# A change to a kernel

A Trainium2 kernel in raw Bass. Each change is traced through the code before it is run; then its result is given, and at the end why.

## The inputs

From the reference program:

~~~python
D_MODEL = 1024
BATCH = 1
SEQ = 256
DEPTH = 2
DEC_BATCH = 8
DEC_SEQ = 1
PAST_LEN = 2048
PAGE_SIZE = 128
N_HEADS = 16
HEAD_DIM = 64
WINDOWS = (128, 512, 2048)
DILATIONS = (1, 4, 16)
N_DGROUPS = 3
BAND = 128
N_BUCKETS = 32
MAX_DISTANCE = 2048
POOL_WINDOWS = (2, 4, 8, 16)
POOL_CH = D_MODEL // 4
POOL_STATE = max(POOL_WINDOWS) - 1
N_EGROUPS = 4
EXPERTS_PER_GROUP = 4
N_EXPERTS = N_EGROUPS * EXPERTS_PER_GROUP
TOP_K = 2
D_EXPERT = D_MODEL // 2
MOE_BLOCK = 1024
N_ATT = (DEPTH + 1) // 2
N_POOL = DEPTH // 2
RMS_EPS = 1e-6
NEG = -1e30
kernel_name = 'hybrid_dilated_pool_hmoe_step'
_drawn_inputs = setup_inputs
def setup_inputs(seed: int = 0) -> dict:
    key = jax.random.key(seed)
    ks = jax.random.split(key, 24)
    def nrm(k, shape, s=1.0):
        return s * jax.random.normal(k, shape, jnp.float32)
    def gain(k, shape):
        return 1.0 + 0.02 * jax.random.normal(k, shape, jnp.float32)
    qkv_cols = N_DGROUPS * 3 * N_HEADS * HEAD_DIM
    hd = N_HEADS * HEAD_DIM
    return {
        'x_prompt': nrm(ks[0], (BATCH, SEQ, D_MODEL)),
        'x_sample': nrm(ks[1], (DEC_BATCH, DEC_SEQ, D_MODEL)),
        'cache_kv_w128': nrm(ks[2], (N_ATT, DEC_BATCH, min(WINDOWS[0], PAST_LEN), 2, N_HEADS, HEAD_DIM)),
        'cache_kv_w512': nrm(ks[3], (N_ATT, DEC_BATCH, min(WINDOWS[1], PAST_LEN), 2, N_HEADS, HEAD_DIM)),
        'cache_kv_w2048': nrm(ks[4], (N_ATT, DEC_BATCH, min(WINDOWS[2], PAST_LEN), 2, N_HEADS, HEAD_DIM)),
        'state_pool': nrm(ks[5], (N_POOL, DEC_BATCH, POOL_STATE, D_MODEL)),
        'w_qkv': nrm(ks[6], (N_ATT, D_MODEL, qkv_cols), D_MODEL ** -0.5),
        'q_norm': gain(ks[7], (N_ATT, N_DGROUPS, HEAD_DIM)),
        'k_norm': gain(ks[8], (N_ATT, N_DGROUPS, HEAD_DIM)),
        'w_o': nrm(ks[9], (N_ATT, hd, D_MODEL), hd ** -0.5),
        'rel_bias': nrm(ks[10], (N_BUCKETS, N_DGROUPS * N_HEADS), 0.1),
        'attn_norm': gain(ks[11], (N_ATT, D_MODEL)),
        'pool_norm': gain(ks[12], (N_POOL, D_MODEL)),
        'pool_w': nrm(ks[13], (N_POOL, len(POOL_WINDOWS), POOL_CH, POOL_CH), POOL_CH ** -0.5),
        'pool_b': nrm(ks[14], (N_POOL, D_MODEL), 0.01),
        'pool_scale': gain(ks[15], (N_POOL, D_MODEL)),
        'ffn_norm': gain(ks[16], (DEPTH, D_MODEL)),
        'router_group_w': nrm(ks[17], (DEPTH, D_MODEL, N_EGROUPS), D_MODEL ** -0.5),
        'router_group_b': nrm(ks[18], (DEPTH, N_EGROUPS), 0.01),
        'router_expert_w': nrm(ks[19], (DEPTH, D_MODEL, N_EXPERTS), D_MODEL ** -0.5),
        'router_expert_b': nrm(ks[20], (DEPTH, N_EXPERTS), 0.01),
        'w_gate': nrm(ks[21], (DEPTH, N_EXPERTS, D_MODEL, D_EXPERT), D_MODEL ** -0.5),
        'w_up': nrm(ks[22], (DEPTH, N_EXPERTS, D_MODEL, D_EXPERT), D_MODEL ** -0.5),
        'w_down': nrm(ks[23], (DEPTH, N_EXPERTS, D_EXPERT, D_MODEL), D_EXPERT ** -0.5),
    }
def setup_inputs(seed=0):
    import zlib
    import numpy as np
    out = dict(_drawn_inputs(seed))
    spreads = {}
    factors = {'q_norm': 3.537,
     'k_norm': 3.595,
     'attn_norm': 2.818,
     'pool_b': 4.857,
     'pool_scale': 11.793,
     'router_expert_b': 19.989,
     'pool_norm': 2.909,
     'ffn_norm': 5.045,
     'router_group_b': 8.0}
    for name, (base, spread) in spreads.items():
        noise = np.random.default_rng([zlib.crc32(name.encode()), seed]).standard_normal(out[name].shape)
        drawn = base * np.exp(spread * noise) if base else spread * noise
        out[name] = __import__('jax').numpy.asarray(drawn.astype(out[name].dtype))
    for name, factor in factors.items():
        out[name] = (out[name] * factor).astype(out[name].dtype)
    return out
~~~

## The kernel

This version passes the check below. Parts that the changes do not touch are left out, as marked.

~~~python
from contextlib import ExitStack
import concourse.bass as bass
from concourse import mybir
ALU = mybir.AluOpType
ACT = mybir.ActivationFunctionType
F32 = mybir.dt.float32
I32 = mybir.dt.int32
AX_X = mybir.AxisListType.X
ds = bass.ds
P = 128
DILATIONS = (1, 4, 16)
WINDOWS = (128, 512, 2048)
POOL_WINDOWS = (2, 4, 8, 16)
NEG = -1e30
RMS_EPS = 1e-6
class Chain:
    def __init__(self, eng, sem):
        self.eng, self.sem, self.base, self.k, self.i, self.per = eng, sem, 0, 0, 0, 0
    def __call__(self, instruction):
        instruction.then_inc(self.sem, 1)
        self.k += 1
        self.eng.wait_ge(self.sem, self.i * self.per + (self.base + self.k))
    def enter(self, i, per, first=0):
        self.base += self.k - first * per
        self.k, self.i, self.per = 0, i, per
    def leave(self, end):
        assert self.k == self.per, (self.k, self.per)
        self.base += end * self.per
        self.k, self.i, self.per = 0, 0, 0
def build(nc, x_prompt, x_sample, cache_w128, cache_w512, cache_w2048, state_pool, w_qkv, q_norm,
# ... lines 31 to 34 left out
    _, SEQ, D = x_prompt.shape
    NS = x_sample.shape[0]
    T = SEQ + NS
    KT = D // P
    G = len(WINDOWS)
    NB, GH = rel_bias.shape
    H = GH // G
    HD = D // H
    PAIRS = H // 2
    BH = NS * H
    NE = w_gate.shape[1]
    FT = w_gate.shape[3] // P
    NG = router_group_w.shape[2]
    EPG = NE // NG
    NR = NG + NE
    LAYERS = w_gate.shape[0]
    STATE = state_pool.shape[2]
    BV = 3 * P
    CW = 512
    SLOT = KT * CW
    TPC = CW // P
    NZ = 3 * KT
    NQK = 2 * KT
    CHUNKS = G * NZ // TPC
    caches = (cache_w128, cache_w512, cache_w2048)
    kv_p, kv_s = (kv128_p, kv512_p, kv2048_p), (kv128_s, kv512_s, kv2048_s)
    HALF = NS // 2
    CAP = 64
    NP = NE // 2
    MAX_ROUNDS = LAYERS * NP * -(-T // CAP)
    assert SEQ == 2 * P and BH == P and KT * P == D and LAYERS == 2 and NZ // TPC == 6
    qkvs_dram = nc.dram_tensor("qkv_of_samples", [NS, 3, G, D], F32, kind="Internal").ap()
    bias_dram = nc.dram_tensor("bias_by_distance", [H, G, BV], F32, kind="Internal").ap()
    with ExitStack() as ctx:
        def sb(name, shape):
            return ctx.enter_context(nc.sbuf_tensor(name, shape, F32))
        def sem(name):
            return ctx.enter_context(nc.semaphore(name))
        ring_lo = sb("ring_lo", [P, 4 * SLOT])
        hT = sb("hT", [P, KT, T])
# ... lines 75 to 78 left out
        ident = sb("ident", [P, P])
# ... lines 80 to 82 left out
        NVEC = 6 * KT + 2 * G
        vec_rows = sb("vec_rows", [NVEC, P])
        vecs = sb("vecs", [P, NVEC])
        gains = sb("gains", [P, 2])
        bucket_s = sb("bucket_s", [NB, G, P + 1])
        tab = sb("tab", [NB + 1, GH])
        tabrep = sb("tabrep", [NB, G, NS, H])
        same_batch = sb("same_batch", [BH, NS])
        rank = sb("rank", [P, NE])
        wr = sb("wr", [P, LAYERS, KT, NR])
        brow = sb("brow", [1, LAYERS, NR])
        rstd = sb("rstd", [P, 2, T])
        small = sb("small", [P, 64])
        tri = sb("tri", [P, P])
        slot_no = sb("slot_no", [P, CAP])
        rounds_f = sb("rounds_f", [P, LAYERS, NP + 1])
        rounds_i = ctx.enter_context(nc.sbuf_tensor("rounds_i", [1, LAYERS * (NP + 1)], I32))
        same_head = sb("same_head", [BH, H])
        def slot(s):
            if s < 4:
                return ring_lo[:, s * SLOT:(s + 1) * SLOT]
            return region_a[:, (s - 4) * SLOT:(s - 3) * SLOT]
        qk = region_a[:, 0:G * 2 * KT * T].rearrange("p (g w k t) -> p g w k t", g=G, w=2, k=KT)
        v_tok = region_a[:, G * 2 * KT * T:].rearrange("p (b g c) -> p b g c", b=2, g=G)
        def cut(start, shape, region=scratch):
            n = 1
            for s in shape:
                n *= s
            assert start + n <= region.shape[1], (start, n)
            names = "abcd"[:len(shape)]
            v = region[:, start:start + n]
            if len(shape) > 1:
                v = v.rearrange(f"p ({' '.join(names)}) -> p {' '.join(names)}",
                                **{c: s for c, s in zip(names, shape)})
            return v
        x_tok = cut(0, (3, D))
        sq = cut(4352, (KT, T))
        bucket_p = cut(6528, (G, BV))
        bias_rows = cut(7680, (G, BV))
# ... lines 122 to 163 left out
        PAD = POOL_WINDOWS[-1]
# ... lines 165 to 174 left out
        bank = [ctx.enter_context(nc.psum_tensor(f"bank{n}", [P, 512], F32)) for n in range(8)]
        spread_bank = [bank[n] for n in (2, 3, 6, 7)]
        z_bank = [bank[n] for n in (0, 1, 6, 7)]
        x_landed, consts_landed, vecs_landed = sem("x_landed"), sem("consts_landed"), sem("vecs_landed")
        cache_copied = sem("cache_copied")
        ring_full = [sem(f"ring_full{n}") for n in range(6)]
        dve_own, pool_own = sem("dve_own"), sem("pool_own")
        setup_done, vecs_turned, bias_made = sem("setup_done"), sem("vecs_turned"), sem("bias_made")
        bias_copied, bias_stored = sem("bias_copied"), sem("bias_stored")
        x_turned, h_filled = sem("x_turned"), sem("h_filled")
        squares_ready, sums_ready = sem("squares_ready"), sem("sums_ready")
        root_ready, u_ready = sem("root_ready"), sem("u_ready")
        z_ready, zsq_ready, zsum_ready = sem("z_ready"), sem("zsq_ready"), sem("zsum_ready")
# ... lines 188 to 199 left out
        scores_ready, biased, exps_ready = sem("scores_ready"), sem("biased"), sem("exps_ready")
# ... lines 201 to 217 left out
        pool_turned, pool_tok_ready, pool_sent = sem("pool_turned"), sem("pool_tok_ready"), sem("pool_sent")
        y_turned, y_ready, y_sent = sem("y_turned"), sem("y_ready"), sem("y_sent")
        block = ctx.enter_context(nc.Block())
        ATTN_G, POOL_G, FFN_G, POOL_B, POOL_S = 0, KT, (2 * KT, 3 * KT), 4 * KT, 5 * KT
        QK_G = 6 * KT
        N_CONSTS = 11 + 2 * LAYERS
        SENT_PER_G = 4
        RING_KV = CHUNKS // 3
        RING_WO = RING_KV + 2
        qkv_chunks = w_qkv[0].rearrange("(k p) (c n) -> c p k n", p=P, n=CW)
# ... lines 228 to 230 left out
        expert_w = (w_gate.rearrange("l e (p k) f -> (l e) p k f", p=P),
                    w_up.rearrange("l e (p k) f -> (l e) p k f", p=P),
                    w_down.rearrange("l e (p k) f -> (l e) p k f", p=P))
        SLOTS = ((2, 3, 4), (5, 0, 1))
        FIRST_USES = (RING_WO + 1, RING_WO + 1, RING_WO, 0, 0, 0)
        def by_weight_row(v, n):
            return v.rearrange("t (p k) -> t k p", k=n)
        def norm_sums(pe, n):
            pe.wait_ge(squares_ready, n + 1)
            for k in range(KT):
                last = nc.tensor.matmul(bank[7][:, 0:T], ones[:], sq[:, k, :], start=(k == 0), stop=(k == KT - 1))
            last.then_inc(sums_ready, 1)
        def norm_root(act_e, n, h_done, count):
            act_e.wait_ge(h_done, count)
            nc.scalar.activation(sq[:, :, :], hT[:], ACT.Square).then_inc(squares_ready, 1)
            act_e.wait_ge(sums_ready, n + 1)
            nc.scalar.activation(rstd[:, 0, :], bank[7][:, 0:T], ACT.Sqrt, bias=epsc[:, 0:1], scale=1.0 / D).then_inc(root_ready, 1)
        def norm_apply(dve, chain, n, gain):
            dve.wait_ge(root_ready, n + 1)
            chain(nc.vector.reciprocal(rstd[:, 1, :], rstd[:, 0, :]))
            for k in range(KT):
                last = nc.vector.scalar_tensor_tensor(out=uT[:, k, :], in0=hT[:, k, :], scalar=vecs[:, gain + k:gain + k + 1],
                                                      in1=rstd[:, 1, :], op0=ALU.mult, op1=ALU.mult)
            last.then_inc(u_ready, 1)
        def all_rounds(eng, layer, one_round, pair_start=None, chain=None):
            eng.wait_ge(rounds_ready, layer + 1)
            with eng.Fori(0, NP) as p:
                first, end = (eng.value_load(rounds_i[0:1, ds(p + (layer * (NP + 1) + n), 1)], min_val=n, max_val=MAX_ROUNDS)
                              for n in range(2))
                if pair_start is not None:
                    chain.enter(p, 2)
                    pair_start(layer, p)
                with eng.Fori(first, end) as q:
                    one_round(q, p)
            if chain is not None:
                chain.leave(NP)
        @block.sync
        def _(sp):
            sp.dma_start(x_tok[:, 0:2, :], x_prompt[0].rearrange("(b p) c -> p b c", p=P)).then_inc(x_landed, 16)
            sp.dma_start(x_tok[0:NS, 2, :], x_sample[:, 0, :]).then_inc(x_landed, 16)
            PIECES = (1, 4, 16)
# ... lines 272 to 276 left out
            def move(g, b, n):
                views = []
                for v in moved[g]:
                    v = v[b] if isinstance(b, int) else v[ds(b, 1)].rearrange("a n x y -> (a n) x y")
                    views.append(v[n] if isinstance(n, int) else v[ds(n, 1)].rearrange("a x y -> (a x) y"))
                sp.dma_start(views[0], views[1]).then_inc(cache_copied, 16)
            N_PIECES = NS * sum(PIECES)
            IN_QKV = 10
            for c in range(3):
                sp.dma_start(slot(c).rearrange("p (k n) -> p k n", k=KT), qkv_chunks[c]).then_inc(ring_full[c], 16)
            sp.wait_ge(consts_landed, 16 * N_CONSTS)
            for b in range(5):
                move(0, b, 0)
            sp.wait_ge(bias_stored, 16)
            for b in range(5, NS):
                move(0, b, 0)
            for n in range(PIECES[1]):
                move(1, 0, n)
            with sp.Fori(1, CHUNKS // 3) as r:
                for c in range(3):
                    sp.wait_ge(z_ready, r * (3 * TPC) + (c - 2) * TPC)
                    sp.dma_start(slot(c).rearrange("p (k n) -> p k n", k=KT),
                                 qkv_chunks[ds(r * 3 + c, 1)].rearrange("a p k n -> p (a k) n")).then_inc(ring_full[c], 16)
                    for n in range(3 * c, 3 * c + 3 + c // 2):
                        move(2, r, n)
            def bias_load(h, b):
                sp.dma_start(bias_t[:, b], bass.AP(tensor=bias_dram.tensor, offset=h * (G * BV),
                                                   ap=[[1, P], [BV, G], [1, SEQ]])).then_inc(bias_landed[b], 16)
            for half in range(2):
                for g in range(G):
# ... lines 307 to 309 left out
                        sp.wait_ge(z_ready, G * NZ - (2 - g) * TPC)
                    sp.dma_start(slot(g).rearrange("p (b c) -> p b c", b=HALF), v_strided[g][half]).then_inc(ring_full[g], 16)
                    if half == 0 and g < 2:
                        move(2, 0, 13 + g)
                if not half:
                    sp.wait_ge(scored, G * NS)
                    sp.wait_ge(qk_new_landed, 16 * NS)
                    sp.wait_ge(v_new_landed, 16)
                    for b in range(4):
                        bias_load(b, b)
                for n in (range(0, 5) if half == 0 else range(5, 7)):
                    move(2, 0, n)
            for s in range(2):
                sp.wait_ge(pv_s_ready, G + s + 1)
                sp.dma_start(slot(s).rearrange("p (k n) -> p k n", k=KT // 2),
                             w_o[0].rearrange("(s k p) n -> s p k n", p=P, s=2)[s]).then_inc(ring_full[s], 16)
            sp.wait_ge(pv_s_ready, 2 * G)
            def expert(e, odd, what):
                s = SLOTS[odd][what]
                src = expert_w[what]
                src = src[e] if isinstance(e, int) else src[ds(e, 1)].rearrange("a p k f -> p (a k) f")
                sp.dma_start(slot(s).rearrange("p (k f) -> p k f", k=FT if what == 2 else KT), src).then_inc(ring_full[s], 16)
            expert(0, 0, 0)
            for n in range(7, 10):
                move(2, 0, n)
            with sp.Fori(1, H // 4) as r:
                for b in range(4):
                    sp.wait_ge(biased, r * 4 + b - 3)
                    bias_load(r * 4 + b, b)
                    move(2, 6, r * 4 + b - 4)
            for n in range(12, 16):
                move(2, 6, n)
            sp.wait_ge(biased, H)
            expert(0, 0, 1)
            sp.wait_ge(qk_staged, PAIRS)
            sp.wait_ge(v_staged, PAIRS)
            expert(0, 0, 2)
            expert(1, 1, 0)
            for n in range(PIECES[1]):
                move(1, 1, n)
            sp.wait_ge(wo_ready, KT)
            expert(1, 1, 1)
            expert(1, 1, 2)
            for n in range(10, 13):
                move(2, 0, n)
            for b in range(2, 7):
                for n in range(PIECES[1]):
                    move(1, b, n)
            def next_pair(r, rounds, moves):
                for what, used, per in ((0, gates_done, 1), (1, ups_done, 1), (2, y_half, 2)):
                    sp.wait_ge(used, rounds * per)
                    for odd in range(2):
                        expert(r * 2 + odd, odd, what)
                    for move_args in moves[what::3]:
                        move(*move_args)
            def rounds_at(layer, p):
                return sp.value_load(rounds_i[0:1, ds(p + layer * (NP + 1), 1)], min_val=1, max_val=MAX_ROUNDS)
            sp.wait_ge(rounds_ready, 1)
            with sp.Fori(1, NP + 1) as p:
                next_pair(p, rounds_at(0, p), [(2, 7, p - 1)])
            for b in range(1, 6):
                for n in range(IN_QKV, 16):
                    move(2, b, n)
            sp.wait_ge(rounds_ready, 2)
            with sp.Fori(1, NP) as p:
                next_pair(p + NP, rounds_at(1, p), [(2, 7, p + 7)])
            for n in range(PIECES[1]):
                move(1, 7, n)
            move(2, 0, 15)
            move(2, 7, 15)
            for b in range(3):
                sp.wait_ge(y_ready, 2 * (b + 1))
                if b < 2:
                    sp.dma_start(y_prompt[0, b * P:(b + 1) * P, :], y_tok[:, b, :]).then_inc(y_sent, 16)
                else:
                    sp.dma_start(y_sample[:, 0, :], y_tok[0:NS, b, :]).then_inc(y_sent, 16)
            sp.wait_ge(y_sent, 48)
            sp.wait_ge(cache_copied, 16 * N_PIECES)
        @block.gpsimd
        def _(pool):
            pool.dma_start(pool_s[0, :, 0:STATE - 1, :].rearrange("b s c -> b (s c)"),
                           state_pool[0, :, 1:STATE, :].rearrange("b s c -> b (s c)")).then_inc(tokens_sent, 16)
            for g in range(G):
                def load_k(b):
                    pool.dma_start(slot(3)[:, b % 4 * D:(b % 4 + 1) * D], k_strided[g][b]).then_inc(k_landed[b % 4], 16)
                def spread_q(b):
                    at = 32 * (b // 3 + 1)
                    if b % 2 == 0 and b <= 2:
                        pool.wait_ge(zn_kept, g * NQK + (NQK - 2 + b))
                    if b >= 1:
                        pool.wait_ge(q_spread, g * NS + b)
                    pool.wait_ge(bias_stored, 16)
                    nc.gpsimd.partition_broadcast(q_rep[b % 2][:, :], q_row[at:at + 1, b % 3, :], channels=P).then_inc(q_spread, 1)
# ... lines 403 to 440 left out
            def stage_qk(pair, u):
                one = ds(pair, 1)
                for blk in range(2):
                    nc.gpsimd.tensor_copy(q_st[:, u, :, blk * P:(blk + 1) * P][:, :, ::-1],
                                          qk[:, :, 0, one, blk * P:(blk + 1) * P].rearrange("p g a t -> p (g a) t"))
                nc.gpsimd.tensor_copy(k_st[:, u], qk[:, :, 1, one, 0:SEQ].rearrange("p g a t -> p (g a) t")).then_inc(qk_staged, 1)
            def stage_v(pair, u):
                nc.gpsimd.tensor_copy(v_st[:, u].rearrange("p b (g c) -> p b g c", g=G),
                                      v_tok[:, :, :, ds(pair * P, P)]).then_inc(v_staged, 1)
# ... lines 450 to 462 left out
            def carry(place):
                return nc.gpsimd.tensor_tensor(small[:, place:place + 1], epsc[:, 0:1], epsc[:, 0:1], ALU.add)
            def pair_start(layer, p):
                e = p * 2
                chain(nc.gpsimd.tensor_copy(pair_at[:, 0], position[:, :, ds(e, 2)]))
                chain(nc.gpsimd.tensor_copy(pair_at[:, 1], gates[:, :, ds(e, 2)]))
                carry(56)
# ... lines 470 to 482 left out
                nc.gpsimd.tensor_scalar(pair_at[:, 0], pair_at[:, 0], -float(CAP), None, ALU.add).then_inc(shifted, 1)
                pool.wait_ge(shifted, q + 1)
                carry(59)
            carry(55).then_inc(place_made, 1)
            for layer in range(LAYERS):
                all_rounds(pool, layer, one_round, pair_start, chain)
        @block.scalar
        def _(ac):
            dma = ac.dma_start
            dma(ident[:], c_ident).then_inc(consts_landed, 16)
            dma(bucket_p[0:NB + 1, :, :], c_bucket_prompt).then_inc(consts_landed, 16)
            dma(bucket_s[:], c_bucket_sample.rearrange("g n k -> n g k")).then_inc(consts_landed, 16)
            dma(tab[0:NB, :], rel_bias).then_inc(consts_landed, 16)
            dma(same_batch[:], c_same_batch).then_inc(consts_landed, 16)
            dma(rank[:], c_rank[:, 0:NE]).then_inc(consts_landed, 16)
            dma(slot_no[:], c_rank[:, NE:NE + CAP]).then_inc(consts_landed, 16)
            dma(same_head[:], c_rank[:, NE + CAP:]).then_inc(consts_landed, 16)
            dma(tri[:], c_tri).then_inc(consts_landed, 16)
            for at, v in ((ATTN_G, attn_norm[0]), (POOL_G, pool_norm[0]), (POOL_B, pool_b[0]), (POOL_S, pool_scale[0])):
                dma(vec_rows[at:at + KT, :], v.rearrange("(k p) -> k p", p=P)).then_inc(vecs_landed, 16)
            dma(vec_rows[FFN_G[0]:FFN_G[0] + 2 * KT, :], ffn_norm.rearrange("l (k p) -> (l k) p", p=P)).then_inc(vecs_landed, 16)
            for w, v in enumerate((q_norm, k_norm)):
                for g in range(G):
                    for t in range(2):
                        dma(vec_rows[QK_G + 2 * g + w:QK_G + 2 * g + w + 1, t * HD:(t + 1) * HD], v[0, g:g + 1, :]).then_inc(vecs_landed, 16)
            for layer in range(LAYERS):
                dma(wr[:, layer, :, 0:NG], router_group_w[layer].rearrange("(k p) g -> p k g", p=P)).then_inc(consts_landed, 16)
                dma(wr[:, layer, :, NG:], router_expert_w[layer].rearrange("(k p) g -> p k g", p=P)).then_inc(consts_landed, 16)
            dma(brow[:, :, 0:NG], router_group_b.rearrange("(a l) g -> a l g", a=1)).then_inc(consts_landed, 16)
            dma(brow[:, :, NG:], router_expert_b.rearrange("(a l) g -> a l g", a=1)).then_inc(consts_landed, 16)
            ac.wait_ge(setup_done, 1)
            norm_root(ac, 0, h_filled, KT)
            ac.wait_ge(bias_copied, 1)
            dma(bias_dram.rearrange("h g d -> h g d"), bias_rows[0:H, :, :]).then_inc(bias_stored, 16)
            ac.wait_ge(bias_stored, 16)
            with ac.Fori(0, G) as g:
                for s in range(NZ + 4):
                    if s < NQK:
# ... lines 521 to 541 left out
                            nc.scalar.activation(v_tok[:, :, ds(g, 1), at].rearrange("p b a c -> p (b a) c"),
                                                 src[:, 0:2 * P].rearrange("p (b c) -> p b c", b=2), ACT.Copy)
                        nc.scalar.activation(qkv_s[0:NS, what, at], src[0:NS, 2 * P:3 * P], ACT.Copy).then_inc(z_stored, 1)
            ac.wait_ge(rows_sent, 16 * G)
            ac.wait_ge(q_sent, 16 * G)
            ac.wait_ge(scored, G * NS)
            ac.wait_ge(zn_kept, G * NQK)
# ... lines 549 to 608 left out
                def one_round(q, p):
                    ac.wait_ge(gathered, q * 2 + 2)
                    nc.scalar.activation(u_rows[:, D // 2:], bank[1][:, :], ACT.Copy).then_inc(rows_act, 1)
                    ac.wait_ge(slots_turned, q * 2 + 2)
                    nc.scalar.activation(u_slots[:, KT // 2:, :], bank[5].rearrange("p (k n) -> p k n", n=P), ACT.Copy).then_inc(slots_act, 1)
                    ac.wait_ge(place_made, q + 2)
                    nc.scalar.activation(place, bank[6][:, 0:T], ACT.Copy).then_inc(place_ready, 1)
                    ac.wait_ge(gates_done, q + 1)
                    nc.scalar.activation(silu, bank[2][:, :], ACT.Silu).then_inc(silu_ready, 1)
                    for a in range(2):
                        ac.wait_ge(y_half, q * 2 + (a + 1))
                        nc.scalar.activation(y_pair[:, a * 512:(a + 1) * 512], bank[4 + a][:, :], ACT.Copy).then_inc(y_copied, 1)
# ... lines 621 to 623 left out
        def _(dve):
# ... lines 625 to 631 left out
                for b in range(2):
                    last = vec.memset(blockones[a * HD:(a + 1) * HD, b * HD:(b + 1) * HD], float(a == b))
            last.then_inc(setup_done, 1)
            dve.wait_ge(vecs_turned, 1)
            chain(vec.tensor_copy(vecs[:], bank[7][:, 0:NVEC]))
            for g in range(G):
                c = QK_G + 2 * g
                last = vec.tensor_scalar(vecs[:, c:c + 1], vecs[:, c:c + 1], float(HD) ** -0.5, None, ALU.mult)
            chain(last)
            for k in range(KT):
                dve.wait_ge(x_turned, k + 1)
                vec.tensor_copy(hT[:, k, :], bank[k % 4][:, 0:T]).then_inc(h_filled, 1)
            dve.wait_ge(bias_made, 1)
            for g in range(G):
                last = vec.tensor_copy(bias_rows[0:H, g, :], bank[4 + g][0:H, 0:BV])
            last.then_inc(bias_copied, 1)
            dve.wait_ge(consts_landed, 16 * N_CONSTS)
            for g in range(G):
                chain(vec.tensor_copy(tabrep[:, g, :, :], tab[0:NB, g * H:(g + 1) * H].rearrange("p (a h) -> p a h", a=1).to_broadcast([NB, NS, H])))
            norm_apply(dve, chain, 0, ATTN_G)
            with dve.Fori(0, G) as g:
                chain.enter(g, NQK + 1 + NS)
                chain(vec.tensor_copy(gains[:], vecs[:, ds(g * 2 + QK_G, 2)]))
# ... lines 655 to 676 left out
                dve.wait_ge(zn_kept, g * NQK + NQK)
            chain.leave(G)
            dve.wait_ge(tokens_sent, 16 * SENT_PER_G * G + 16)
            vec.memset(p_masked, 0.0)
            dve.wait_ge(qk_new_landed, 16 * NS)
            chain(vec.tensor_tensor(qk_prod, qk_new[:, 0], qk_new[:, 1], ALU.mult))
            chain(vec.tensor_reduce(out=small[:, 32:32 + G], in_=qk_prod, axis=AX_X, op=ALU.add))
# ... lines 684 to 745 left out
            def wide(v, n):
                return v.to_broadcast([P, 3, n])
# ... lines 748 to 772 left out
                def first_of_largest(src, top, out):
                    chain(vec.tensor_reduce(out=top, in_=src, axis=AX_X, op=ALU.max))
                    chain(vec.tensor_tensor(out, src, wide(top, NE), ALU.is_equal))
                    chain(vec.tensor_tensor(out, out, rk.to_broadcast([P, 3, NE]), ALU.mult))
                    chain(vec.tensor_reduce(out=r[3][:, :, 0:1], in_=out, axis=AX_X, op=ALU.max))
                    chain(vec.tensor_tensor(out, out, wide(r[3][:, :, 0:1], NE), ALU.is_equal))
# ... lines 779 to 820 left out
            def experts(layer):
                dve.wait_ge(rounds_ready, layer + 1)
                all_rounds(dve, layer, one_round)
                vec.memset(small[:, 62:63], 0.0).then_inc(layer_added, 1)
# ... lines 825 to 864 left out
        @block.tensor
        def _(pe):
            mm = nc.tensor.matmul
            pe.wait_ge(consts_landed, 16 * N_CONSTS)
            pe.wait_ge(setup_done, 1)
            pe.wait_ge(vecs_landed, 16 * (5 + 4 * G))
            nc.tensor.transpose(bank[7][:, 0:NVEC], vec_rows[:], ident[0:NVEC, 0:NVEC]).then_inc(vecs_turned, 1)
            pe.wait_ge(x_landed, 32)
            for k in range(KT):
                if k >= 4:
                    pe.wait_ge(h_filled, k - 3)
                for b in range(2):
                    nc.tensor.transpose(bank[k % 4][:, b * P:(b + 1) * P], x_tok[:, b, k * P:(k + 1) * P], ident[:])
                nc.tensor.transpose(bank[k % 4][:, SEQ:T], x_tok[0:NS, 2, k * P:(k + 1) * P], ident[0:NS, 0:NS]).then_inc(x_turned, 1)
            for g in range(G):
                last = mm(bank[4 + g][0:H, 0:BV], tab[:, g * H:(g + 1) * H], bucket_p[0:NB + 1, g, :], start=True, stop=True)
            last.then_inc(bias_made, 1)
            norm_sums(pe, 0)
            pe.wait_ge(u_ready, 1)
            pe.wait_ge(bias_copied, 1)
            with pe.Fori(0, G) as g:
                for s in range(NZ + 3):
                    if s < NZ:
# ... lines 888 to 894 left out
                        for k in range(KT):
                            last = mm(z_bank[s % 4][:, 0:T], w[:, k, at:at + P], uT[:, k, :], start=(k == 0), stop=(k == KT - 1))
                        last.then_inc(z_ready, 1)
                    if 1 <= s <= NQK:
                        n = s - 1
                        pe.wait_ge(zsq_ready, g * NQK + (n + 1))
                        if n >= 2:
# ... lines 902 to 912 left out
                        nc.tensor.transpose(dst[0:NS, 2 * P:3 * P], zn[:, n % 4, SEQ:T], ident[:]).then_inc(z_turned, 1)
                pe.wait_ge(z_stored, g * NZ + NZ)
            pe.wait_ge(scored, G * NS)
            for g in range(G):
                at = g * (P + 1)
                mm(bank[0][:, at:at + P + 1], tabrep[:, g, :, :].rearrange("p b h -> p (b h)"), bucket_s[:, g, :], start=True, stop=False)
                last = mm(bank[0][:, at:at + P], s_keys[:, g, :], ident[:], start=False, stop=True)
# ... lines 920 to 1001 left out
            def router(layer, n_norm):
# ... lines 1003 to 1013 left out
                        last = nc.tensor.transpose(bank[2 * b + k // 4][0:n, k % 4 * P:(k % 4 + 1) * P], uT[:, k, b * P:b * P + n], ident[:])
                        if k % 4 == 3:
                            last.then_inc(u_turned, 1)
                pe.wait_ge(chosen_ready, layer + 1)
                sizes = (P, P, NS)
                for b in range(3):
                    out = bank[6][0:sizes[b], 64 + b * NE:64 + (b + 1) * NE]
# ... lines 1021 to 1031 left out
                def weights_there(s):
                    pe.wait_ge(ring_full[s], p * 16 + 16 * (layer * NP + FIRST_USES[s] + 1))
# ... lines 1034 to 1052 left out
                def both_experts(out, lhs, w, k_tiles, columns):
                    for e in range(2):
                        weights_there(SLOTS[e][w])
                    for k in range(k_tiles):
                        for e in range(2):
                            rows = slice(e * CAP, (e + 1) * CAP)
                            last = mm(out[rows, :], lhs[:, k, rows], weights[e][w][:, k, columns], start=(k == 0), stop=(k == k_tiles - 1))
                    return last
# ... lines 1061 to 1076 left out
            def experts(layer):
                all_rounds(pe, layer, lambda q, p: one_round(q, p, layer))
# ... lines 1079 to 1109 left out
def constants():
# ... lines 1111 to 1114 left out
    def bucket(dist):
        df = np.maximum(dist, exact).astype(np.float32)
        large = exact + (np.log(df / np.float32(exact)) / np.float32(math.log(max_distance / exact))
                         * np.float32(n_buckets - exact)).astype(np.int32)
        return np.where(dist < exact, dist, np.minimum(large, n_buckets - 1))
# ... lines 1120 to 1130 left out
    rank = np.tile(np.concatenate([16 - np.arange(16), np.arange(64)]).astype(np.float32), (P, 1))
    rank = np.concatenate([rank, np.tile(np.eye(16, dtype=np.float32), (ns, 1))], 1)
# ... lines 1133 to 1141 left out
_INS = ['x_prompt', 'x_sample', 'cache_kv_w128', 'cache_kv_w512', 'cache_kv_w2048', 'state_pool', 'w_qkv', 'q_norm',
        'k_norm', 'w_o', 'rel_bias', 'attn_norm', 'pool_norm', 'pool_w', 'pool_b', 'pool_scale', 'ffn_norm',
        'router_group_w', 'router_group_b', 'router_expert_w', 'router_expert_b', 'w_gate', 'w_up', 'w_down']
_OUTS = [(1, 256, 1024), (8, 1, 1024), (1, 1, 128, 2, 16, 64), (1, 1, 256, 2, 16, 64), (1, 1, 256, 2, 16, 64),
         (1, 1, 15, 1024), (1, 8, 128, 2, 16, 64), (1, 8, 512, 2, 16, 64), (1, 8, 2048, 2, 16, 64), (1, 8, 15, 1024)]
def kernel(**inputs):
# ... lines 1148 to 1154 left out
    for name, a in given:
        arrays[f"in_{name}_dram"] = a
        args.append(nc.dram_tensor(f"in_{name}_dram", a.shape, _mybir.dt.from_np(a.dtype), kind="ExternalInput").ap())
    for i, shape in enumerate(_OUTS):
        args.append(nc.dram_tensor(f"out_{i}_dram", shape, _mybir.dt.float32, kind="ExternalOutput").ap())
# ... lines 1160 to 1163 left out
~~~

## The check

Each version is built for the chip and then run in the instruction-level simulator with its race detector on. The run must end, and the outputs must be finite and agree with the reference within bounds. A version can fail by a data race, a semaphore race, a deadlock, NaN or inf, wrong values, a read of memory that it has not written, or a refusal by the build. The simulator fills memory that was never written with NaN and refuses most reads of bytes that still belong to an earlier tile.

## Change 1, to the kernel above

~~~diff
--- before.py
+++ after.py
@@ -175,7 +175,9 @@
         bank = [ctx.enter_context(nc.psum_tensor(f"bank{n}", [P, 512], F32)) for n in range(8)]
         spread_bank = [bank[n] for n in (2, 3, 6, 7)]
         z_bank = [bank[n] for n in (0, 1, 6, 7)]
-        x_landed, consts_landed, vecs_landed = sem("x_landed"), sem("consts_landed"), sem("vecs_landed")
+        x_landed, ident_landed, vecs_landed = sem("x_landed"), sem("ident_landed"), sem("vecs_landed")
+        tri_landed = sem("tri_landed")
+        bias_parts_landed, consts_landed = sem("bias_parts_landed"), sem("consts_landed")
         cache_copied = sem("cache_copied")
         ring_full = [sem(f"ring_full{n}") for n in range(6)]
         dve_own, pool_own = sem("dve_own"), sem("pool_own")
@@ -218,9 +220,12 @@
         pool_turned, pool_tok_ready, pool_sent = sem("pool_turned"), sem("pool_tok_ready"), sem("pool_sent")
         y_turned, y_ready, y_sent = sem("y_turned"), sem("y_ready"), sem("y_sent")
         block = ctx.enter_context(nc.Block())
+        BIAS_BANK = (4, 5, 6)
+        COPIES = {"first_chunks": 7, "chunk": (3, 3, 3), "sample_half": (5, 2), "heads_end": 2, "router_0": 20,
+                  "pair": (((1, 0, 0), (1, 0, 1)), ((1, 0, 0), (1, 0, 1))), "pool": 24}
         ATTN_G, POOL_G, FFN_G, POOL_B, POOL_S = 0, KT, (2 * KT, 3 * KT), 4 * KT, 5 * KT
         QK_G = 6 * KT
-        N_CONSTS = 11 + 2 * LAYERS
+        N_CONSTS = 7 + 2 * LAYERS
         SENT_PER_G = 4
         RING_KV = CHUNKS // 3
         RING_WO = RING_KV + 2
@@ -280,25 +285,22 @@
                     v = v[b] if isinstance(b, int) else v[ds(b, 1)].rearrange("a n x y -> (a n) x y")
                     views.append(v[n] if isinstance(n, int) else v[ds(n, 1)].rearrange("a x y -> (a x) y"))
                 sp.dma_start(views[0], views[1]).then_inc(cache_copied, 16)
-            N_PIECES = NS * sum(PIECES)
-            IN_QKV = 10
+            pieces = [(g, b, n) for g in range(G) for b in range(NS) for n in range(PIECES[g])]
+            moves_begun = []
+            def move_next(count):
+                for g, b, n in pieces[len(moves_begun):len(moves_begun) + count]:
+                    move(g, b, n)
+                    moves_begun.append((g, b, n))
             for c in range(3):
                 sp.dma_start(slot(c).rearrange("p (k n) -> p k n", k=KT), qkv_chunks[c]).then_inc(ring_full[c], 16)
-            sp.wait_ge(consts_landed, 16 * N_CONSTS)
-            for b in range(5):
-                move(0, b, 0)
+            sp.wait_ge(bias_parts_landed, 32)
+            move_next(5)
             sp.wait_ge(bias_stored, 16)
-            for b in range(5, NS):
-                move(0, b, 0)
-            for n in range(PIECES[1]):
-                move(1, 0, n)
-            with sp.Fori(1, CHUNKS // 3) as r:
-                for c in range(3):
-                    sp.wait_ge(z_ready, r * (3 * TPC) + (c - 2) * TPC)
-                    sp.dma_start(slot(c).rearrange("p (k n) -> p k n", k=KT),
-                                 qkv_chunks[ds(r * 3 + c, 1)].rearrange("a p k n -> p (a k) n")).then_inc(ring_full[c], 16)
-                    for n in range(3 * c, 3 * c + 3 + c // 2):
-                        move(2, r, n)
+            move_next(COPIES["first_chunks"])
+            for c in range(3, CHUNKS):
+                sp.wait_ge(z_ready, (c - 2) * TPC)
+                sp.dma_start(slot(c % 3).rearrange("p (k n) -> p k n", k=KT), qkv_chunks[c]).then_inc(ring_full[c % 3], 16)
+                move_next(COPIES["chunk"][c % 3])
             def bias_load(h, b):
                 sp.dma_start(bias_t[:, b], bass.AP(tensor=bias_dram.tensor, offset=h * (G * BV),
                                                    ap=[[1, P], [BV, G], [1, SEQ]])).then_inc(bias_landed[b], 16)
@@ -310,15 +312,14 @@
                         sp.wait_ge(z_ready, G * NZ - (2 - g) * TPC)
                     sp.dma_start(slot(g).rearrange("p (b c) -> p b c", b=HALF), v_strided[g][half]).then_inc(ring_full[g], 16)
                     if half == 0 and g < 2:
-                        move(2, 0, 13 + g)
+                        move_next(1)
                 if not half:
                     sp.wait_ge(scored, G * NS)
                     sp.wait_ge(qk_new_landed, 16 * NS)
                     sp.wait_ge(v_new_landed, 16)
                     for b in range(4):
                         bias_load(b, b)
-                for n in (range(0, 5) if half == 0 else range(5, 7)):
-                    move(2, 0, n)
+                move_next(COPIES["sample_half"][half])
             for s in range(2):
                 sp.wait_ge(pv_s_ready, G + s + 1)
                 sp.dma_start(slot(s).rearrange("p (k n) -> p k n", k=KT // 2),
@@ -326,57 +327,42 @@
             sp.wait_ge(pv_s_ready, 2 * G)
             def expert(e, odd, what):
                 s = SLOTS[odd][what]
-                src = expert_w[what]
-                src = src[e] if isinstance(e, int) else src[ds(e, 1)].rearrange("a p k f -> p (a k) f")
-                sp.dma_start(slot(s).rearrange("p (k f) -> p k f", k=FT if what == 2 else KT), src).then_inc(ring_full[s], 16)
+                sp.dma_start(slot(s).rearrange("p (k f) -> p k f", k=FT if what == 2 else KT), expert_w[what][e]).then_inc(ring_full[s], 16)
             expert(0, 0, 0)
-            for n in range(7, 10):
-                move(2, 0, n)
-            with sp.Fori(1, H // 4) as r:
-                for b in range(4):
-                    sp.wait_ge(biased, r * 4 + b - 3)
-                    bias_load(r * 4 + b, b)
-                    move(2, 6, r * 4 + b - 4)
-            for n in range(12, 16):
-                move(2, 6, n)
+            move_next(3)
+            for h in range(4, H):
+                sp.wait_ge(biased, h - 3)
+                bias_load(h, h % 4)
+                move_next(1)
+            move_next(COPIES["heads_end"])
             sp.wait_ge(biased, H)
             expert(0, 0, 1)
             sp.wait_ge(qk_staged, PAIRS)
             sp.wait_ge(v_staged, PAIRS)
             expert(0, 0, 2)
             expert(1, 1, 0)
-            for n in range(PIECES[1]):
-                move(1, 1, n)
+            move_next(4)
             sp.wait_ge(wo_ready, KT)
             expert(1, 1, 1)
             expert(1, 1, 2)
-            for n in range(10, 13):
-                move(2, 0, n)
-            for b in range(2, 7):
-                for n in range(PIECES[1]):
-                    move(1, b, n)
-            def next_pair(r, rounds, moves):
+            move_next(COPIES["router_0"])
+            def next_pair(pair, rounds, copies):
                 for what, used, per in ((0, gates_done, 1), (1, ups_done, 1), (2, y_half, 2)):
                     sp.wait_ge(used, rounds * per)
                     for odd in range(2):
-                        expert(r * 2 + odd, odd, what)
-                    for move_args in moves[what::3]:
-                        move(*move_args)
+                        expert(pair * 2 + odd, odd, what)
+                    move_next(copies[what])
             def rounds_at(layer, p):
-                return sp.value_load(rounds_i[0:1, ds(p + layer * (NP + 1), 1)], min_val=1, max_val=MAX_ROUNDS)
+                at = layer * (NP + 1) + p
+                return sp.value_load(rounds_i[0:1, at:at + 1], min_val=1, max_val=MAX_ROUNDS)
             sp.wait_ge(rounds_ready, 1)
-            with sp.Fori(1, NP + 1) as p:
-                next_pair(p, rounds_at(0, p), [(2, 7, p - 1)])
-            for b in range(1, 6):
-                for n in range(IN_QKV, 16):
-                    move(2, b, n)
+            for p in range(1, NP + 1):
+                next_pair(p, rounds_at(0, p), COPIES["pair"][0][p % 2])
+            move_next(COPIES["pool"])
             sp.wait_ge(rounds_ready, 2)
-            with sp.Fori(1, NP) as p:
-                next_pair(p + NP, rounds_at(1, p), [(2, 7, p + 7)])
-            for n in range(PIECES[1]):
-                move(1, 7, n)
-            move(2, 0, 15)
-            move(2, 7, 15)
+            for p in range(1, NP):
+                next_pair(p + NP, rounds_at(1, p), COPIES["pair"][1][p % 2])
+            move_next(len(pieces) - len(moves_begun))
             for b in range(3):
                 sp.wait_ge(y_ready, 2 * (b + 1))
                 if b < 2:
@@ -384,11 +370,12 @@
                 else:
                     sp.dma_start(y_sample[:, 0, :], y_tok[0:NS, b, :]).then_inc(y_sent, 16)
             sp.wait_ge(y_sent, 48)
-            sp.wait_ge(cache_copied, 16 * N_PIECES)
+            sp.wait_ge(cache_copied, 16 * len(moves_begun))
         @block.gpsimd
         def _(pool):
             pool.dma_start(pool_s[0, :, 0:STATE - 1, :].rearrange("b s c -> b (s c)"),
                            state_pool[0, :, 1:STATE, :].rearrange("b s c -> b (s c)")).then_inc(tokens_sent, 16)
+            pool.dma_start(tri[:], c_tri).then_inc(tri_landed, 16)
             for g in range(G):
                 def load_k(b):
                     pool.dma_start(slot(3)[:, b % 4 * D:(b % 4 + 1) * D], k_strided[g][b]).then_inc(k_landed[b % 4], 16)
@@ -483,21 +470,14 @@
                 nc.gpsimd.tensor_scalar(pair_at[:, 0], pair_at[:, 0], -float(CAP), None, ALU.add).then_inc(shifted, 1)
                 pool.wait_ge(shifted, q + 1)
                 carry(59)
+            pool.wait_ge(consts_landed, 16 * N_CONSTS)
             carry(55).then_inc(place_made, 1)
             for layer in range(LAYERS):
                 all_rounds(pool, layer, one_round, pair_start, chain)
         @block.scalar
         def _(ac):
             dma = ac.dma_start
-            dma(ident[:], c_ident).then_inc(consts_landed, 16)
-            dma(bucket_p[0:NB + 1, :, :], c_bucket_prompt).then_inc(consts_landed, 16)
-            dma(bucket_s[:], c_bucket_sample.rearrange("g n k -> n g k")).then_inc(consts_landed, 16)
-            dma(tab[0:NB, :], rel_bias).then_inc(consts_landed, 16)
-            dma(same_batch[:], c_same_batch).then_inc(consts_landed, 16)
-            dma(rank[:], c_rank[:, 0:NE]).then_inc(consts_landed, 16)
-            dma(slot_no[:], c_rank[:, NE:NE + CAP]).then_inc(consts_landed, 16)
-            dma(same_head[:], c_rank[:, NE + CAP:]).then_inc(consts_landed, 16)
-            dma(tri[:], c_tri).then_inc(consts_landed, 16)
+            dma(ident[:], c_ident).then_inc(ident_landed, 16)
             for at, v in ((ATTN_G, attn_norm[0]), (POOL_G, pool_norm[0]), (POOL_B, pool_b[0]), (POOL_S, pool_scale[0])):
                 dma(vec_rows[at:at + KT, :], v.rearrange("(k p) -> k p", p=P)).then_inc(vecs_landed, 16)
             dma(vec_rows[FFN_G[0]:FFN_G[0] + 2 * KT, :], ffn_norm.rearrange("l (k p) -> (l k) p", p=P)).then_inc(vecs_landed, 16)
@@ -505,15 +485,19 @@
                 for g in range(G):
                     for t in range(2):
                         dma(vec_rows[QK_G + 2 * g + w:QK_G + 2 * g + w + 1, t * HD:(t + 1) * HD], v[0, g:g + 1, :]).then_inc(vecs_landed, 16)
-            for layer in range(LAYERS):
-                dma(wr[:, layer, :, 0:NG], router_group_w[layer].rearrange("(k p) g -> p k g", p=P)).then_inc(consts_landed, 16)
-                dma(wr[:, layer, :, NG:], router_expert_w[layer].rearrange("(k p) g -> p k g", p=P)).then_inc(consts_landed, 16)
-            dma(brow[:, :, 0:NG], router_group_b.rearrange("(a l) g -> a l g", a=1)).then_inc(consts_landed, 16)
-            dma(brow[:, :, NG:], router_expert_b.rearrange("(a l) g -> a l g", a=1)).then_inc(consts_landed, 16)
+            dma(bucket_p[0:NB + 1, :, :], c_bucket_prompt).then_inc(bias_parts_landed, 16)
+            dma(tab[0:NB, :], rel_bias).then_inc(bias_parts_landed, 16)
             ac.wait_ge(setup_done, 1)
             norm_root(ac, 0, h_filled, KT)
             ac.wait_ge(bias_copied, 1)
             dma(bias_dram.rearrange("h g d -> h g d"), bias_rows[0:H, :, :]).then_inc(bias_stored, 16)
+            dma(bucket_s[:], c_bucket_sample.rearrange("g n k -> n g k")).then_inc(consts_landed, 16)
+            dma(same_batch[:], c_same_batch).then_inc(consts_landed, 16)
+            dma(rank[:], c_rank[:, 0:NE]).then_inc(consts_landed, 16)
+            dma(slot_no[:], c_rank[:, NE:NE + CAP]).then_inc(consts_landed, 16)
+            dma(same_head[:], c_rank[:, NE + CAP:]).then_inc(consts_landed, 16)
+            dma(brow[:, :, 0:NG], router_group_b.rearrange("(a l) g -> a l g", a=1)).then_inc(consts_landed, 16)
+            dma(brow[:, :, NG:], router_expert_b.rearrange("(a l) g -> a l g", a=1)).then_inc(consts_landed, 16)
             ac.wait_ge(bias_stored, 16)
             with ac.Fori(0, G) as g:
                 for s in range(NZ + 4):
@@ -542,6 +526,9 @@
                             nc.scalar.activation(v_tok[:, :, ds(g, 1), at].rearrange("p b a c -> p (b a) c"),
                                                  src[:, 0:2 * P].rearrange("p (b c) -> p b c", b=2), ACT.Copy)
                         nc.scalar.activation(qkv_s[0:NS, what, at], src[0:NS, 2 * P:3 * P], ACT.Copy).then_inc(z_stored, 1)
+            for layer in range(LAYERS):
+                dma(wr[:, layer, :, 0:NG], router_group_w[layer].rearrange("(k p) g -> p k g", p=P)).then_inc(consts_landed, 16)
+                dma(wr[:, layer, :, NG:], router_expert_w[layer].rearrange("(k p) g -> p k g", p=P)).then_inc(consts_landed, 16)
             ac.wait_ge(rows_sent, 16 * G)
             ac.wait_ge(q_sent, 16 * G)
             ac.wait_ge(scored, G * NS)
@@ -632,23 +619,22 @@
                 for b in range(2):
                     last = vec.memset(blockones[a * HD:(a + 1) * HD, b * HD:(b + 1) * HD], float(a == b))
             last.then_inc(setup_done, 1)
+            for k in range(KT):
+                dve.wait_ge(x_turned, k + 1)
+                vec.tensor_copy(hT[:, k, :], bank[k % 4][:, 0:T]).then_inc(h_filled, 1)
             dve.wait_ge(vecs_turned, 1)
-            chain(vec.tensor_copy(vecs[:], bank[7][:, 0:NVEC]))
+            chain(vec.tensor_copy(vecs[:], bank[5][:, 0:NVEC]))
             for g in range(G):
                 c = QK_G + 2 * g
                 last = vec.tensor_scalar(vecs[:, c:c + 1], vecs[:, c:c + 1], float(HD) ** -0.5, None, ALU.mult)
             chain(last)
-            for k in range(KT):
-                dve.wait_ge(x_turned, k + 1)
-                vec.tensor_copy(hT[:, k, :], bank[k % 4][:, 0:T]).then_inc(h_filled, 1)
+            norm_apply(dve, chain, 0, ATTN_G)
             dve.wait_ge(bias_made, 1)
             for g in range(G):
-                last = vec.tensor_copy(bias_rows[0:H, g, :], bank[4 + g][0:H, 0:BV])
+                last = vec.tensor_copy(bias_rows[0:H, g, :], bank[BIAS_BANK[g]][0:H, 0:BV])
             last.then_inc(bias_copied, 1)
-            dve.wait_ge(consts_landed, 16 * N_CONSTS)
             for g in range(G):
                 chain(vec.tensor_copy(tabrep[:, g, :, :], tab[0:NB, g * H:(g + 1) * H].rearrange("p (a h) -> p a h", a=1).to_broadcast([NB, NS, H])))
-            norm_apply(dve, chain, 0, ATTN_G)
             with dve.Fori(0, G) as g:
                 chain.enter(g, NQK + 1 + NS)
                 chain(vec.tensor_copy(gains[:], vecs[:, ds(g * 2 + QK_G, 2)]))
@@ -677,6 +663,7 @@
                 dve.wait_ge(zn_kept, g * NQK + NQK)
             chain.leave(G)
             dve.wait_ge(tokens_sent, 16 * SENT_PER_G * G + 16)
+            dve.wait_ge(consts_landed, 16 * N_CONSTS)
             vec.memset(p_masked, 0.0)
             dve.wait_ge(qk_new_landed, 16 * NS)
             chain(vec.tensor_tensor(qk_prod, qk_new[:, 0], qk_new[:, 1], ALU.mult))
@@ -865,10 +852,8 @@
         @block.tensor
         def _(pe):
             mm = nc.tensor.matmul
-            pe.wait_ge(consts_landed, 16 * N_CONSTS)
+            pe.wait_ge(ident_landed, 16)
             pe.wait_ge(setup_done, 1)
-            pe.wait_ge(vecs_landed, 16 * (5 + 4 * G))
-            nc.tensor.transpose(bank[7][:, 0:NVEC], vec_rows[:], ident[0:NVEC, 0:NVEC]).then_inc(vecs_turned, 1)
             pe.wait_ge(x_landed, 32)
             for k in range(KT):
                 if k >= 4:
@@ -876,10 +861,14 @@
                 for b in range(2):
                     nc.tensor.transpose(bank[k % 4][:, b * P:(b + 1) * P], x_tok[:, b, k * P:(k + 1) * P], ident[:])
                 nc.tensor.transpose(bank[k % 4][:, SEQ:T], x_tok[0:NS, 2, k * P:(k + 1) * P], ident[0:NS, 0:NS]).then_inc(x_turned, 1)
+            pe.wait_ge(vecs_landed, 16 * (5 + 4 * G))
+            nc.tensor.transpose(bank[5][:, 0:NVEC], vec_rows[:], ident[0:NVEC, 0:NVEC]).then_inc(vecs_turned, 1)
+            norm_sums(pe, 0)
+            pe.wait_ge(bias_parts_landed, 32)
+            pe.wait_ge(root_ready, 1)
             for g in range(G):
-                last = mm(bank[4 + g][0:H, 0:BV], tab[:, g * H:(g + 1) * H], bucket_p[0:NB + 1, g, :], start=True, stop=True)
+                last = mm(bank[BIAS_BANK[g]][0:H, 0:BV], tab[:, g * H:(g + 1) * H], bucket_p[0:NB + 1, g, :], start=True, stop=True)
             last.then_inc(bias_made, 1)
-            norm_sums(pe, 0)
             pe.wait_ge(u_ready, 1)
             pe.wait_ge(bias_copied, 1)
             with pe.Fori(0, G) as g:
@@ -913,6 +902,7 @@
                         nc.tensor.transpose(dst[0:NS, 2 * P:3 * P], zn[:, n % 4, SEQ:T], ident[:]).then_inc(z_turned, 1)
                 pe.wait_ge(z_stored, g * NZ + NZ)
             pe.wait_ge(scored, G * NS)
+            pe.wait_ge(consts_landed, 16 * N_CONSTS)
             for g in range(G):
                 at = g * (P + 1)
                 mm(bank[0][:, at:at + P + 1], tabrep[:, g, :, :].rearrange("p b h -> p (b h)"), bucket_s[:, g, :], start=True, stop=False)
@@ -1014,6 +1004,7 @@
                         last = nc.tensor.transpose(bank[2 * b + k // 4][0:n, k % 4 * P:(k % 4 + 1) * P], uT[:, k, b * P:b * P + n], ident[:])
                         if k % 4 == 3:
                             last.then_inc(u_turned, 1)
+                pe.wait_ge(tri_landed, 16)
                 pe.wait_ge(chosen_ready, layer + 1)
                 sizes = (P, P, NS)
                 for b in range(3):
~~~

### Trace

1. The hunks, in order.
- New semaphores: `ident_landed`, `tri_landed`, `bias_parts_landed`.
- `BIAS_BANK = (4, 5, 6)`, a `COPIES` table, `N_CONSTS` 15 → 11.
- SP: `move_next` over `pieces`; first wait is `bias_parts_landed >= 32`; the chunk `Fori` is unrolled (`z_ready`, `ring_full`).
- SP: sample-half moves through `move_next`.
- SP: head and pair loops unrolled, static `value_load`, final `cache_copied` wait.
- Pool: `tri` DMA on `tri_landed`; `consts_landed` wait before `carry(55)`.
- ACT: `ident` on its own semaphore; `bucket_p` and `tab` on `bias_parts_landed`; seven constants after the bias store; four `wr` DMAs after the z loop.
- DVE: `hT` copies first; `vecs` read from `bank[5]` instead of `bank[7]`; `norm_apply` ahead of the bias copies; `consts_landed` wait moved behind the z loop.
- PE: the `vec_rows` transpose goes to `bank[5]`, after the x transposes; `norm_sums` ahead of the bias matmuls, which wait on `bias_parts_landed` and `root_ready`; later waits on `consts_landed` and `tri_landed`.

2. Counts. `consts_landed` receives `bucket_s`, `same_batch`, `rank`, `slot_no`, `same_head` and two `brow` (7), plus four `wr`: 11 = 7 + 2·2, total 176. Pool, DVE and PE each wait for 176. `bias_parts_landed` receives 2 × 16, and SP and PE wait for 32. `vecs_landed` receives 4 + 1 + 12 = 17 DMAs against `16 * (5 + 4 * G)` = 272. `ident_landed` and `tri_landed` have one DMA and a wait of 16 each. The Trainium skill, DMA: Bandwidth & Descriptors, says only the full count means that all data landed; each of these waits is at the full count.

3. Moves. `pieces` holds 8 · 21 = 168 entries. Running sum: 5 + 7 = 12; chunks 3..17, 15 × 3 → 57; +2 +5 +2 → 66; +3 +12 +2 → 83; +4 +20 → 107. Layer 0 pairs p = 1..8 alternate 2 and 1, giving 12 → 119; +24 → 143. Layer 1 pairs p = 1..7 give 4·2 + 3·1 = 11 → 154. The last call moves 14. Each piece is issued once, and the final wait is 16 · 168 = 2688, the old value.

4. Unrolled waits. Chunks: old `r * 12 + (c - 2) * 4`, new `(c - 2) * 4` on the global index. Chunk 3 waits for 4 (old 12 − 8), chunk 10 for 32 (old 36 − 4), chunk 17 for 60 (old 60). Heads: h = 4 waits for `biased >= 1`, h = 15 for 12, buffer `h % 4`; both match `r * 4 + b - 3`. `rounds_at` reads columns 1..8 and 10..16, the same as `p + layer * 9`. SP's program now holds 15 `value_load`s instead of 2 inside loops; the Trainium skill does not say how many registers a sequencer has, so that point stays open and carries no finding.

5. Can the new order block? PE: x transposes need `h_filled`, which DVE now produces first. `norm_sums` needs `squares_ready`, from ACT after `h_filled >= 8`. The bias matmuls need `root_ready >= 1`, from ACT after `sums_ready`. DVE passes `vecs_turned`, `root_ready`, then `bias_made`; PE raises `bias_made` without any DVE step beyond `h_filled`. `consts_landed` reaches 176 only after ACT leaves the z loop. The waits of DVE and PE sit after their own z loops, and PE's follows `scored`, whose producer lines are left out. ACT issues the `wr` DMAs before its waits on `rows_sent`, `q_sent` and `scored`. No cycle appears in the printed lines.

6. `bank[7]` and `bank[0..3]`. `bank[7]` no longer holds the vectors; `norm_sums` writes it and ACT reads it after `sums_ready`. Banks 0..3 keep `x_turned` / `h_filled`: k = 4 waits for 1, k = 7 for 4. The `tabrep` copies read `tab[0:NB]` after `bias_made`, which PE raises after `bias_parts_landed >= 32`. That chain covers the removed DVE wait.

7. `bank[5]` now has two users. First write: `transpose(bank[5][:, 0:NVEC], vec_rows[:], ...)`, NVEC = 6·8 + 2·3 = 54, so partitions 0..127, columns 0..53. Read: `chain(vec.tensor_copy(vecs[:], bank[5][:, 0:NVEC]))`, after `vecs_turned >= 1`. Second write: g = 1 gives `BIAS_BANK[1]` = 5, so `mm(bank[5][0:16, 0:384], ..., start=True)`. The overlap is partitions 0..15, columns 0..53. What makes this matmul wait for DVE's copy? PE's waits between the two writes are these:
- `squares_ready >= 1`: ACT's Square, after `h_filled >= 8`. The eight `h_filled` increments come from the `hT` copies, which DVE now issues before the `vecs` copy, so they complete without it.
- `bias_parts_landed >= 32`: two DMAs, unrelated to DVE.
- `root_ready >= 1`: ACT's Sqrt, after `sums_ready`, which PE itself raises.

The copy increments only the chain's semaphore, and only DVE waits on that in `Chain.__call__`. The first DVE increment behind the copy that PE observes is `u_ready`, and `pe.wait_ge(u_ready, 1)` stands after `last.then_inc(bias_made, 1)`. In the old code the copy preceded the `hT` copies and read `bank[7]`, so `h_filled` came behind a completed, chained read; the reordering removes that link. The Trainium skill, PSUM — Partial Sum Buffer, says two engines on one bank × quadrant at once collide with no arbitration, so access must be guarded by a semaphore. DVE's read and PE's write share bank 5, quadrant 0, and the same bytes, and no semaphore path joins them. This is an unordered write after read.

8. Does timing hide it? The copy is likely to finish early, since eight matmuls and a Sqrt lie before the bias matmul. Values may therefore come out right, but the missing edge is the same on every schedule, and the race detector is on.

9. Remaining places. Banks 4 and 6 have no earlier printed user, and the z loop, which uses `bank[6]`, starts after `bias_copied >= 1`. `bucket_s` is read by PE after `consts_landed >= 176`. `slot_no` and `rank` are covered by the Pool and DVE waits where those precede the readers; `one_round` and `router` are partly left out. `tri` is awaited in `router` at 16, a value that stays met for layer 1. The readers of `same_batch` and `same_head` are not printed. The bias store DMA still follows `bias_copied`.

10. Weighing. Counts agree with their waits, move totals and unrolled waits with the old values, and no cycle was found. One fault follows from printed lines: step 7, the g = 1 bias matmul overwriting `bank[5][0:16, 0:54]` with nothing ordering it after the `vecs` copy. It lies in the set-up phase, ahead of anything in the omitted parts. A register refusal at build would come earlier but rests on nothing printed. The forecast is a data race on PSUM `bank[5]`.

Verdict before the run: it fails with a data race (chance of passing: 5 in 100).

### Result

The version failed with a data race.

~~~text
PsumBankConflict: PSUM bank conflict (core 0): PE WRITE(bank5) and the earlier DVE READ(bank5) both use PSUM bank 5, partitions 0-31, and nothing orders them: the earlier instruction is DVE instruction #17 and engine PE is only synchronized with DVE instructions through #16.
Prior Instruction I-1823 : DVE TensorCopy wait:S[vecs_turned]>=1 out=[dt.float32@vecs_set:[[54, 128], [1, 54]]] in=[dt.float32@bank5_set:[[512, 128], [1, 54]]]  update:S[dve_own]++1
Current Instruction I-3062 :  PE Matmult out=[dt.float32@bank5_set:[[512, 16], [1, 384]]] in=[dt.float32@scratch_set+6912:[[10752, 33], [1, 384]], dt.float32@tab_set+16:[[48, 33], [1, 16]]] start_tensor_calc=True stop_tensor_calc=True tile_size=(64, 32) tile_position=(0, 0) 
~~~

## Trying a fix

Step 7 found this fault: DVE instruction #17, I-1823, is the `vecs` copy; I-3062 is the g = 1 bias matmul on `bank5`; PE knows DVE only through #16. The matmul needs a bank already released: `bank[7]` is, through the printed `root_ready` wait.

~~~diff
--- before.py
+++ after.py
@@ -221,5 +221,5 @@
         y_turned, y_ready, y_sent = sem("y_turned"), sem("y_ready"), sem("y_sent")
         block = ctx.enter_context(nc.Block())
-        BIAS_BANK = (4, 5, 6)
+        BIAS_BANK = (4, 7, 6)
         COPIES = {"first_chunks": 7, "chunk": (3, 3, 3), "sample_half": (5, 2), "heads_end": 2, "router_0": 20,
                   "pair": (((1, 0, 0), (1, 0, 1)), ((1, 0, 0), (1, 0, 1))), "pool": 24}
~~~

The g = 1 matmul now writes `bank[7]`, whose last reader is ACT's Sqrt; PE has waited for `root_ready >= 1`. DVE reads it after `bias_made`, and the z loop reuses it after `bias_copied >= 1`. The 384 columns fit, and `bank[5]` keeps only the vectors until then. No count or wait changes. The remaining risk is a second fault in left-out readers of the delayed constants. Chance of passing: 89 in 100.

The patched version passed the check.

The run confirms that with the g = 1 bias matmul on `bank[7]` the check finds no race; the patched version was not run on a chip. The patch cures the fault and adds no order, since `pe.wait_ge(root_ready, 1)` already stood there. No overlap and no part of the change is given up. Moving `pe.wait_ge(u_ready, 1)` above the bias matmuls would also mend it, with more order than needed.

## Why change 1 failed

The Trainium skill, PSUM — Partial Sum Buffer, requires a semaphore between two engines on one bank × quadrant; the check applies the same rule. Before the change the vectors had `bank[7]` to themselves at that point, and the chained copy came ahead of the `hT` copies, so `h_filled` covered it. On a chip an overlap would give `PSUM_COLLISION` or wrong `vecs`; whether the two accesses overlap in time was not measured.

The trace in hindsight. Step 7 decided it and holds: it named the pair and went through each wait of PE between the two writes. The first result settles step 4's open point on 15 `value_load`s: the version was built and reached the simulator. The absence of a cycle in step 5 and the coverage of constants in step 9 rested partly on left-out lines (`scored`, `one_round`, `router`). The first run stopped before them, and the patched version ran through them and passed. Step 10 says that the fault lies ahead of anything in the omitted parts, which is too broad: lines 625 to 631, left out, stand in DVE's code before the `vecs` copy. The printed lines carry step 7 without them. Step 8's guess that the copy finishes early is not tested by either run.

To carry over. When a change gives a PSUM bank a second user or reorders one engine's instructions, follow each wait before the other engine's access back to the first access's own completion. An increment from an instruction now issued ahead of that first access no longer covers it.
